# A change to a kernel

A Trainium2 kernel in raw Bass. Each change is traced through the code before it is run; then its result is given, and at the end why.

## The inputs

From the reference program:

~~~python
D_MODEL = 1024
BATCH = 1
SEQ = 512
DEPTH = 1
GRID_W = 64
CTX_LEN = 256
CONV_W = 1024
CONV_K = 3
N_HEADS = 16
HEAD_DIM = 64
ATTN_W = N_HEADS * HEAD_DIM
WIN_ROWS_MAX = 8
WIN_COLS = 16
ROPE_BASE = 10000.0
EPS = 1e-6
N_BRANCH = 2
IN_SIZES = [CONV_W] * 4 + [ATTN_W] * 4 + [D_MODEL] * N_BRANCH
IN_COLS = sum(IN_SIZES)
K_OFF = 4 * CONV_W + ATTN_W
V_END = 4 * CONV_W + 3 * ATTN_W
MEM_LEN = 256
N_DIFF_HEADS = 4
DIFF_V_DIM = 2 * HEAD_DIM
N_FOX_HEADS = 8
N_MEM_HEADS = 4
MEM_HEAD_DIM = D_MODEL // N_MEM_HEADS
D_FF = 4 * D_MODEL
N_BUCKETS = 32
MAX_DISTANCE = 128
Q_BLOCK = 128
DIFF_QK_W = N_DIFF_HEADS * 2 * HEAD_DIM
DIFF_V_W = N_DIFF_HEADS * DIFF_V_DIM
FOX_W = N_FOX_HEADS * HEAD_DIM
IN_SPLITS = [DIFF_QK_W, DIFF_QK_W, DIFF_V_W, FOX_W, FOX_W, FOX_W, N_FOX_HEADS, D_MODEL, D_MODEL]
IN_COLS_2 = int(sum(IN_SPLITS))
IN_OFFSETS = [int(v) for v in np.cumsum(IN_SPLITS)[:-1]]
_drawn_inputs = setup_inputs
def setup_inputs(seed=0):
    out = dict(first_inputs(seed))
    for name, value in second_inputs(seed + 1).items():
        if name != "x":
            out[name + "_2"] = value
    return out
def setup_inputs(seed=0):
    import zlib
    import numpy as np
    out = dict(_drawn_inputs(seed))
    spreads = {}
    factors = {'conv_b': 7.726,
     'rpb': 8.0,
     'lambda_q1_2': 8.0,
     'lambda_k1_2': 3.715,
     'lambda_q2_2': 3.159,
     'g_subln_2': 8.0,
     'g_mix_2': 3.924,
     'g_mem_q_2': 8.0,
     'g_mem_kv_2': 8.0,
     'g_mlp_2': 8.862,
     'g_final_2': 8.749}
    for name, (base, spread) in spreads.items():
        noise = np.random.default_rng([zlib.crc32(name.encode()), seed]).standard_normal(out[name].shape)
        drawn = base * np.exp(spread * noise) if base else spread * noise
        out[name] = __import__('jax').numpy.asarray(drawn.astype(out[name].dtype))
    for name, factor in factors.items():
        out[name] = (out[name] * factor).astype(out[name].dtype)
    return out
~~~

## The kernel

This version passes the check below. Parts that the changes do not touch are left out, as marked.

~~~python
import concourse.bass as bass
from concourse import mybir
from contextlib import ExitStack
import math
import numpy as np
D = 1024
SEQ = 512
KT = D // 128
GW, GR = 64, 8
CTX = 256
WIN = 16
JW = 256
# ... lines 13 to 17 left out
PHASES = [("V", 4, 24), ("QK", 8, 24), ("CONV", 16, 32), ("ZB", 8, 12), ("GO", 16, 32),
          ("WO", 4, 8), ("MKV", 8, 16), ("FL", 1, 1), ("V2", 4, 16), ("DQK", 4, 8), ("FQK", 4, 8),
          ("GO2", 12, 32), ("WO2", 4, 8), ("QM", 4, 8), ("OM", 4, 8), ("MLP", 32, 64)]
JB, GB = {}, {}
# ... lines 22 to 26 left out
P_PRE, P_POST, P_BMOD, P_CW, P_CB = 0, 8, 16, 40, 64
# ... lines 28 to 30 left out
class Chain:
    def __init__(self, eng, sem):
        self.eng, self.sem, self.n, self.off = eng, sem, 0, 0
    def link(self, ins):
        self.n += 1
        ins.then_inc(self.sem, 1)
        self.eng.wait_ge(self.sem, self.off + self.n)
# ... lines 38 to 45 left out
def build(nc, A, out):
# ... lines 47 to 49 left out
    with ctx:
# ... lines 51 to 55 left out
        wh = sb("wh", [128, 2, KT, JW], f32r)
# ... lines 57 to 100 left out
        cum16, ncum16 = view(rarena, 120, (SEQ,)), view(rarena, 122, (SEQ,))
        sel16 = view(rarena, 124, (8, 128))
        q2, k2, pt2 = qs, ks, [R(112, SEQ), R(116, SEQ)]
# ... lines 104 to 129 left out
        xin, rstd, tmp = [F(20, SEQ), F(22, SEQ)], F(24, SEQ), F(26, SEQ)
# ... lines 131 to 146 left out
        one1 = ones[:, 0:1]
        acc = [ctx.enter_context(nc.psum_tensor(f"acc{n}", [128, SEQ], f32)) for n in range(2)]
        S = [ctx.enter_context(nc.psum_tensor(f"S{n}", [128, SEQ], f32)) for n in range(2)]
# ... lines 150 to 158 left out
        def s_(name):
            if name not in sems:
                sems[name] = sem(name)
            return sems[name]
# ... lines 163 to 180 left out
        def acc_wait_ready(eng, it, per, base):
            eng.wait_ge(s_("acc_ready"), job_no(it, per, base) + 1)
# ... lines 183 to 237 left out
        def _(pe):
            mm = nc.tensor.matmul
            def mm3(o, w, m, start, stop):
                mm(o, w[0], m[0], start=start, stop=False)
                mm(o, w[0], m[1], start=False, stop=False)
                return mm(o, w[1], m[0], start=False, stop=stop)
# ... lines 244 to 260 left out
            def token_group(base, gbase, it, gper, stat, n=JW, rows=KT):
                s = base % 2
                acc_wait_free(pe, it, gper, gbase)
                for k in range(KT):
                    st = stat(k)
                    o = acc[gbase % 2][:, 0:n]
                    mm(o, st[0], wh[:, s, k], start=k == 0, stop=False)
                    mm(o, st[0], wl[:, s, k], start=False, stop=False)
                    last = mm(o, st[1], wh[:, s, k], start=False, stop=k == KT - 1)
                last.then_inc(s_("acc_ready"), 1)
            def norm_sum(bank, src, n=SEQ):
                return mm(bank[:, 0:n], ones[:], src, start=True, stop=True)
# ... lines 273 to 276 left out
            for n in range(9):
                if n < 8:
                    pe.wait_ge(s_(f"wmod_in{n}"), 16)
                    W(pe, "mrow_ready", n - 1)
                    for k in range(KT):
                        last = mm(O[n % 2][0:2, 0:256], silc[:, 2 * k:2 * k + 2], wmod_a[:, k, 256 * n:256 * n + 256],
# ... lines 283 to 312 left out
            mm(S[0][:], relb[0:32], onehot[0:32, 0:SEQ], start=True, stop=True)
            mm(S[1][:, 0:128], relb[0:32], onehot[0:32, SEQ:NDIST], start=True, stop=True)\
# ... lines 315 to 322 left out
                    acc_wait_free(pe, it, 6, g + gi)
                x, w = (h, SEQ) if gi < 2 else (hc, CTX)
                for k in range(k0, k1):
                    last = mm3(acc[(g + gi) % 2][:, 0:w], wt(base % 2, k, min(gi, 1)), at(x, slice(None), k),
                               k == 0, k == KT - 1)
                if k1 == KT:
                    last.then_inc(s_("acc_ready"), 1)
            def scores_nb(it, pc, i, o):
                qb, e, sl = i // 2, i % 2, pc % 2
                if i == 0:
                    pe.wait_ge(s_("rope_lo"), it * 4 + 2 * pc + 2)
                    wait_evacuated(pe, it, 6, GB["QK"] + 3 * pc + 2)
                r = slice(64 * e, 64 * e + 64)
                q = at(qs[sl], r, slice(128 * qb, 128 * qb + 128))
                kk = at(ks[sl], r)
                seam = tuple(t.rearrange("p (c n) -> p c n", n=64)[:, 7::-7, :] for t in kk)
                if qb == 0:
                    sets = [(0, 128, seam), (128, 128, at(kk, slice(None), slice(64, 192)))]
                elif qb == 3:
                    sets = [(0, 128, at(kk, slice(None), slice(320, 448))), (128, 128, seam)]
                else:
                    sets = [(0, 256, at(kk, slice(None), slice(128 * qb - 64, 128 * qb + 192)))]
                for c0, n, m in sets + [(256, 256, at(kcs[sl], r))]:
                    last = mm3(o[:, c0:c0 + n], q, m, True, True)
                return last
            def weighted(o, p, v, w, first, last_block):
                if not first:
                    mm(o[:, 0:w], p[1], v[:, 0:w], start=False, stop=False)
                last = mm(o[:, 0:2 * w], p[0], v, start=first, stop=last_block and not first)
                if first:
                    last = mm(o[:, 0:w], p[1], v[:, 0:w], start=False, stop=last_block)
                return last
            def values_nb(it, pc, i, o, p):
                if i < 0:
                    pc, i = pc - 1, i + 8
                qb, e = i // 2, i % 2
                c0 = it * 512 + (256 * pc + 128 * e)
                for b in range(4):
                    vb = V[:, (qb - 1) % 4 if b == 0 else qb] if b < 2 else Vc[:, b - 2]
                    last = weighted(o, at(p, slice(None), slice(128 * b, 128 * b + 128)),
                                    vb[:, bass.ds(c0, 128)], 64, b == 0, b == 3)
                return last
            def scores_causal(fox):
                def scores(it, pc, i, o):
                    qb, e, sl = i // 2, i % 2, pc % 2
                    n = 128 * (qb + 1)
                    if i == 0:
                        pe.wait_ge(s_("qk2_lo"), 2 * (pc + 4 * fox) + 2)
                    r = slice(64 * e, 64 * e + 64)
                    last = mm3(o[:, 0:n], at(q2[sl], r, slice(128 * qb, n)), at(k2[sl], r, slice(0, n)), True, not fox)
                    if fox:
                        hd = 2 * pc + e
                        mm(o[:, 0:n], sel16[0:16, hd], ncum16[0:16, 0:n], start=False, stop=False)
                        for b in range(qb + 1):
                            last = mm(o[:, 128 * b:128 * b + 128], cum16[0:16, 128 * qb:n], sel16[0:16, hd],
                                      start=False, stop=b == qb)
                    return last
                return scores
            def values_causal(fox):
                def values(it, pc, i, o, p):
                    if i < 0:
                        pc, i = pc - 1, i + 8
                    qb, e = i // 2, i % 2
                    c0, w = (D + 256 * pc + 128 * e, 64) if fox else (256 * pc, 128)
                    for b in range(qb + 1):
                        last = weighted(o, at(p, slice(None), slice(128 * b, 128 * b + 128)),
                                        v2[:, b, c0:c0 + 2 * w], w, b == 0, b == qb)
                    return last
                return values
            def scores_mm(it, pc, i, o):
                if i == 0:
                    pe.wait_ge(s_("qm_lo"), 2 * pc + 2)
                if i == 0 and pc == 0:
                    pe.wait_ge(s_("mkv_back"), 16)
                for t in range(2):
                    last = mm3(o[:, 0:CTX], at(qm[pc % 2], slice(None), t, slice(128 * i, 128 * i + 128)),
                               at(mk, slice(None), 2 * pc + t), t == 0, t == 1)
                return last
            def values_mm(it, pc, i, o, p):
                if i < 0:
                    pc, i = pc - 1, i + 4
                for b in range(2):
                    last = mm3(o[:, 0:256], at(p, slice(None), slice(128 * b, 128 * b + 128)),
                               at(mv, slice(None), b, slice(256 * pc, 256 * pc + 256)), b == 0, b == 1)
                return last
            def attend(s, it, pc, first, last_pair, scores, values, part=None):
                def made(j):
                    return (j >= 0 or not first) and j < s.n
                for i in range(s.n + (4 if last_pair else 0)):
                    g, gh = step_no(s, it, pc, i), step_half(s, it, pc, i)
                    a = i % 2
                    if i < s.n:
                        W(pe, "exp_done", g - 1)
                        scores(it, pc, i, S[a]).then_inc(s_("qk_done"), 1)
                        if part:
                            part(it, pc, i)
                    if made(i - 1):
                        pe.wait_ge(s_("exp_done"), g)
                        W(pe, "plo_done", g - 2)
                        b = 1 - a
                        for c0 in range(0, s.cols((i - 1) % s.n), 128):
                            tr = nc.tensor.transpose(T[b][:, c0:c0 + 128], s.P[b][:, c0:c0 + 128], ident[:])
                        tr.then_inc(s_("t_done"), 1)
                    if s is MM and made(i - 3):
                        b = 1 - a
                        pe.wait_ge(s_(f"o_free{b}"), step_half(s, it, pc, i - 3) + 1)
                        for c0 in range(0, 256, 128):
                            tr = nc.tensor.transpose(O[b][:, 256 + c0:384 + c0], osbm[b][:, c0:c0 + 128], ident[:])
                        tr.then_inc(s_("ot_done"), 1)
# ... lines 432 to 479 left out
            for c in range(4):
# ... lines 481 to 486 left out
                for k in range(KT):
                    s, o = (base + 1) % 2, acc[(g + 2) % 2][0:2, 0:JW]
                    mm(o, silr[:, 0, 2 * k:2 * k + 2], wh[:, s, k], start=k == 0, stop=False)
                    mm(o, silr[:, 0, 2 * k:2 * k + 2], wl[:, s, k], start=False, stop=False)
                    last = mm(o, silr[:, 1, 2 * k:2 * k + 2], wh[:, s, k], start=False, stop=k == KT - 1)
# ... lines 492 to 507 left out
            for c in range(8):
# ... lines 509 to 519 left out
                if c == 6:
                    pe.wait_ge(s_("acc1_done"), KT)
                    norm_sum(S[0], acc_sq[:])
                    for b in range(4):
                        last = mm(S[1][:, b:b + 1], acc_sq[:, 128 * b:128 * b + 128], one1, start=True, stop=True)
                    last.then_inc(s_("sum_done"), 1)
            base, g = JB["FL"], GB["FL"]
# ... lines 527 to 622 left out
        def _(act):
            f = nc.scalar.activation
            ex = Chain(act, s_("act_own"))
# ... lines 626 to 629 left out
            def hi_of(name, it, gper, g, dst, src):
                acc_wait_ready(act, it, gper, g)
# ... lines 632 to 642 left out
            def root(x):
                rms, bank, w = ((rstd_c, S[1], CTX), (rstd_x, S[0], SEQ))[x]
                act.wait_ge(s_("sum0_done"), x + 1)
                f(rms, bank[:, 0:w], ACT.Sqrt, scale=1.0 / D, bias=eps).then_inc(s_("rms0_ready"), 1)
# ... lines 647 to 671 left out
            f(lamt[:, 2:4], lamt[:, 0:2], ACT.Exp).then_inc(s_("lam_exp"), 1)
            act.wait_ge(s_("relt_sum"), 1)
            act.dma_start(t_dram, relt[0:4]).then_inc(s_("relt_out"), 16)
            def load_strips(it, pc):
                for e in range(2):
                    hd = it * 4 + (2 * pc + e)
                    if isinstance(it, int):
                        src = A["rpb"][hd]
                    else:
                        src = A["rpb"][bass.ds(hd, 1)].rearrange("a n -> (a n)")
# ... lines 682 to 689 left out
            def kc_hi(it, pc):
                g = GB["QK"] + 3 * pc + 2
                acc_wait_ready(act, it, 6, g)
# ... lines 693 to 696 left out
            def attend(s, it, pc, first, last_pair, extra=None):
                def made(j):
                    return (j >= 0 or not first) and j < s.n
                for i in range(s.n + (4 if last_pair else 0)):
                    g = step_no(s, it, pc, i)
                    a, b = i % 2, 1 - i % 2
                    if i < s.n:
# ... lines 704 to 706 left out
                        f(s.P[a][:, 0:n], S[a][:, 0:n], ACT.Exp, bias=negmax[:, cc:cc + 1],
# ... lines 708 to 713 left out
                    if s is NB and a == 0 and made(i - 4) and made(i - 3):
                        o = ot_no(s, it, pc, i)
                        act.wait_ge(s_("ot_done"), o + 1)
                        qb = (i // 2 - 2) % 4
                        if qb == 0:
                            W(act, "o_spilled", it * 32 + 16 * pc)
                        f(stage[:, 128 * qb:128 * qb + 128], O[1][:, 256:384], ACT.Copy).then_inc(s_("ot_free"), 1)
                        if qb == 3:
# ... lines 722 to 728 left out
                    if s is FX and a == 0 and made(i - 4) and made(i - 3):
                        o = ot_no(s, it, pc, i)
                        act.wait_ge(s_("ot_done"), o + 1)
                        qb, pr = (i // 2 - 2) % 4, pc - 1 if i < 4 else pc
                        f(oab2[:, :, 0, pr, 128 * qb:128 * qb + 128], O[1][:, 256:512].rearrange("p (x n) -> p x n", x=2), ACT.Copy)\
# ... lines 734 to 740 left out
                    if made(i - 2) and not (s is DF and a == 1):
# ... lines 742 to 754 left out
                        f(dst, O[a][:, 0:w], ACT.Copy, scale=rinv[:, cc:cc + 1])\
# ... lines 756 to 775 left out
            with act.Fori(0, 4) as it:
                for c in range(4):
                    split_hi(act, it, 4, JB["CONV"] + c + 1)
                    for t in range(2):
                        g = GB["CONV"] + 2 * c + t
                        if c == 0:
                            acc_wait_ready(act, it, 8, g)
                            free_acc(f(c_t[:, t], acc[g % 2][:], ACT.Copy), g)
                        if c == 1:
                            wait_evacuated(act, it, 8, g)
                            f(y_t[:, t], u_t[:, t], ACT.Identity, bias=par[:, bass.ds(it * 2 + (P_CB + t), 1)],
                              scale=par[:, bass.ds(it * 2 + (P_CW + 8 + t), 1)]).then_inc(s_("tap_ready"), 1)
                        if c == 3:
                            acc_wait_ready(act, it, 8, g)
                            f(sg_t[:, t], acc[g % 2][:], ACT.Sigmoid).then_inc(s_("zsig_ready"), 1)
                    if c == 2:
                        acc_wait_ready(act, it, 8, GB["CONV"] + 5)
# ... lines 793 to 800 left out
            for c in range(4):
                split_hi(act, 0, 2, JB["ZB"] + 2 * c + 1)
                for t in range(2):
                    g = GB["ZB"] + 3 * c + t
                    if t == 1:
                        acc_wait_ready(act, 0, 2, g)
                        split_hi(act, 0, 2, JB["ZB"] + 2 * c + 2)
                    acc_wait_ready(act, 0, 2, g)
# ... lines 809 to 816 left out
                acc_wait_ready(act, 0, 2, GB["ZB"] + 3 * c + 2)
                W(act, "gcol_done", c)
                free_acc(f(grow[0:2], acc[(GB["ZB"] + 3 * c + 2) % 2][0:2, 0:JW], ACT.Copy), GB["ZB"] + 3 * c + 2)
            with act.Fori(0, 4) as it:
                for c in range(4):
                    split_hi(act, it, 4, JB["GO"] + c + 1)
                    for t in range(2):
                        g = GB["GO"] + 2 * c + t
                        if c in (0, 2):
                            acc_wait_ready(act, it, 8, g)
                            free_acc(f((ga_t, gb_t)[c // 2][:, t], acc[g % 2][:], ACT.Sigmoid), g)
                    if c == 1:
                        acc_wait_ready(act, it, 8, GB["GO"] + 3)
# ... lines 830 to 835 left out
            for m in range(KT):
# ... lines 837 to 840 left out
                    for k in range(KT):
                        W(act, "accm_done", k)
                        f(sqm, mem[:, k], ACT.Square).then_inc(s_("sqm_ready"), 1)
                if m == 4:
                    act.wait_ge(s_("summ_done"), 1)
                    f(rstd_m, S[1][:, 0:CTX], ACT.Sqrt, scale=1.0 / D, bias=eps).then_inc(s_("rmsm_ready"), 1)
                if m == 6:
                    for k in range(KT):
                        act.wait_ge(s_("hmf_ready"), k + 1)
                        f(hm[0][:, k], mem[:, k], ACT.Copy).then_inc(s_("hm_hi"), 1)
                if m == 7:
                    act.wait_ge(s_("accm_done"), KT)
                g = GB["WO"] + m
                acc_wait_ready(act, 0, 2, g)
                f(nat_out(y[:, m]), nat(acc[g % 2][:]), ACT.Copy, scale=gtp[:, m:m + 1]).then_inc(s_("y_ready"), 1)
                act.wait_ge(s_("y_ready"), m + 1)
                W(act, "accy_done", m)
                free_acc(f(nat_out(sq), nat(acc[g % 2][:]), ACT.Square), g)
            act.wait_ge(s_("hm_ready"), KT)
            for k in range(2):
                act.dma_start(xin[k], A["x_natural"][:, k]).then_inc(s_(f"xin{k}"), 16)
            def x1_tile(k):
                act.wait_ge(s_("x1_ready"), k + 1)
                f(h2[0][:, k], y[:, k], ACT.Copy, scale=par[:, P_MIX + k:P_MIX + k + 1]).then_inc(s_("h2_hi"), 1)
                W(act, "acc1_done", k)
                f(sq, y[:, k], ACT.Square).then_inc(s_("sq1_ready"), 1)
                if k < 6:
                    act.dma_start(xin[k % 2], A["x_natural"][:, k + 2]).then_inc(s_(f"xin{k % 2}"), 16)
            for c in range(8):
                split_hi(act, 0, 2, JB["MKV"] + c + 1)
                for t in range(2):
                    g = GB["MKV"] + 2 * c + t
                    dst = mk[0][:, 2 * c + t] if c < 4 else mv[0][:, t, 256 * (c - 4):256 * (c - 4) + 256]
                    hi_of("mkv_hi", 0, 2, g, dst, acc[g % 2][:, 0:256])
                if c == 0:
                    act.wait_ge(s_("sum_done"), 1)
                    f(rstd, S[0][:], ACT.Sqrt, scale=1.0 / D, bias=eps).then_inc(s_("rms_ready"), 1)
                if 1 <= c < 5:
                    x1_tile(2 * c - 2)
                    x1_tile(2 * c - 1)
                if c == 4:
                    wait_evacuated(act, 0, 2, GB["MKV"] + 7)
                    act.dma_start(mkv_dram[:, 0:16 * 256], mkv_all[:, 0:16 * 256]).then_inc(s_("mkv_spilled"), 16)
                if c == 5:
                    act.dma_start(x_dram, y).then_inc(s_("x_spilled"), 16)
                if c == 6:
                    act.wait_ge(s_("sum_done"), 2)
                    f(rstd, S[0][:], ACT.Sqrt, scale=1.0 / D, bias=eps).then_inc(s_("rms_ready"), 1)
                    f(rcol, S[1][:, 0:4], ACT.Sqrt, scale=1.0 / D, bias=eps).then_inc(s_("rms_ready"), 1)
            for t in range(2):
# ... lines 891 to 904 stand in the diff
                    n = 128 if c < 2 else 64
# ... lines 906 to 918 stand in the diff
                    for n, dst in ((0, cum16), (2, ncum16)):
                        act.dma_start(dst[0:8].bitcast(f32), cumst[n][0:8].bitcast(f32)).then_inc(s_("cum_in"), 16)
                        act.dma_start(dst[8:16].bitcast(f32), cumst[n + 1][0:8].bitcast(f32)).then_inc(s_("cum_in"), 16)
            act.wait_ge(s_("cum_in"), 64)
            act.wait_ge(s_("x_spilled"), 16)
            def load_strip2(n):
                src = bass.AP(t_dram.tensor, n * NDIST, [[1, 128], [1, SEQ]])
                act.dma_start(strip2[n % 2], src).then_inc(s_(f"strip2_in{n % 2}"), 16)
            load_strip2(0)
            load_strip2(1)
            act.dma_start(cmask, A["cmask"]).then_inc(s_("attn2_in"), 16)
            act.dma_start(gsub, A["gsub"]).then_inc(s_("attn2_in"), 16)
            def qk2_hi(n, x):
                wait_evacuated(act, 0, 2, GB["DQK"] + 2 * n + x)
                f((q2, k2)[x][n % 2][0], tmp, ACT.Copy).then_inc(s_("qk2_hi"), 1)
            split_hi(act, 0, 2, JB["DQK"] + 1)
            qk2_hi(0, 0)
            qk2_hi(0, 1)
            def extra2(fox):
                def extra(it, pc, i):
                    n = pc + 4 * fox + 1
                    if i == 1:
                        act.wait_ge(s_("acc_ready"), GB["DQK"] + 2 * n)
                        if n < 8:
                            split_hi(act, 0, 2, JB["DQK"] + n + 1)
                    if i == 3 and n < 8:
                        qk2_hi(n, 0)
                    if i == 6 and n < 8:
                        qk2_hi(n, 1)
                    if not fox and i == 0 and pc in (1, 2):
                        act.wait_ge(s_("bias_done"), DF.g0 + 8 * pc)
                        load_strip2(pc + 1)
                return extra
            def square_sub(pc, qb):
                act.wait_ge(s_("o_free1"), step_half(DF, 0, pc, 2 * qb + 1) + 1)
                t = 4 * qb + pc
                W(act, "subsq_done", 4 * pc + qb)
                f(subsq, odiff[:, t], ACT.Square, accum_out=ssum[:, t:t + 1]).then_inc(s_("subsq_done"), 1)
            def extra_diff(it, pc, i):
                extra2(0)(it, pc, i)
                if pc and i < 8 and i % 2:
                    square_sub(pc - 1, i // 2)
            def extra_fox(it, pc, i):
                extra2(1)(it, pc, i)
                if pc == 0 and i < 4:
                    square_sub(3, i)
                    if i == 3:
                        act.wait_ge(s_("subsq_done"), 16)
                        f(srst, ssum, ACT.Sqrt, scale=1.0 / 128, bias=eps).then_inc(s_("srms_ready"), 1)
            for pc in range(4):
                attend(DF, 0, pc, pc == 0, pc == 3, extra_diff)
# ... lines 970 to 985 left out
            def stream(name, job, group, n, gain):
# ... lines 987 to 989 left out
                f(xg[0][:, n], y[:, n], ACT.Copy, scale=par[:, gain + n:gain + n + 1]).then_inc(s_("xg_hi"), 1)
# ... lines 991 to 999 left out
            f(rstd, S[0][:], ACT.Sqrt, scale=1.0 / D, bias=eps).then_inc(s_("rms_ready"), 1)
            def qm_hi(n, x):
                wait_evacuated(act, 0, 2, GB["QM"] + 2 * n + x)
                f(qm[n % 2][0][:, x], tmp, ACT.Copy).then_inc(s_("qm_hi"), 1)
# ... lines 1004 to 1015 left out
            def up(it, per, gper, c, jb, gb, done0):
                split_hi(act, it, per, jb + c + 1)
                if done0 == 0 and c == 0:
                    act.wait_ge(s_("sum_done"), 4)
                    f(rstd, S[0][:], ACT.Sqrt, scale=1.0 / D, bias=eps).then_inc(s_("rms_ready"), 1)
# ... lines 1021 to 1023 left out
            def down(it, per, gper, c, jb, gb):
                split_hi(act, it, per, jb + c + 1)
                for t in range(2):
                    acc_wait_ready(act, it, gper, gb + 2 * c + t)
# ... lines 1028 to 1045 left out
            f(rstd, S[0][:], ACT.Sqrt, scale=1.0 / D, bias=eps).then_inc(s_("rms_ready"), 1)
        @block.vector
        def _(v):
            own = Chain(v, s_("dve_own"))
            link = own.link
            tt, stt, ts = nc.vector.tensor_tensor, nc.vector.scalar_tensor_tensor, nc.vector.tensor_scalar
            MUL, ADD, SUB, MAX, MIN = ALU.mult, ALU.add, ALU.subtract, ALU.max, ALU.min
            def lo(dst, src, hi):
                return tt(dst, src, hi.bitcast(f32), SUB)
            def vec(col, n=1):
                return par[:, col:col + n]
            def reciprocal_of(sem_value, t):
                v.wait_ge(s_("rms_ready"), sem_value)
                link(nc.vector.reciprocal(t, t))
# ... lines 1060 to 1075 left out
            link(nc.vector.reciprocal(rstd_c, rstd_c))
            for k in range(KT):
                last = tt(ctx0[:, k], ctx0[:, k], rstd_c, MUL)
            link(last)
            v.wait_ge(s_("rms0_ready"), 2)
            link(nc.vector.reciprocal(rstd_x, rstd_x))
            for k in range(KT):
                last = tt(x0[:, k], x0[:, k], rstd_x, MUL)
            link(last)
# ... lines 1085 to 1088 left out
            link(last)
            for s, ax in ((1, mod_ac), (0, mod_ax)):
                last = stt(ax, mods[:, 8:16, s], 1.0, vec(P_PRE, 8), ADD, MUL)
            link(last)
# ... lines 1093 to 1117 left out
            link(tt(lamv[:, 0:2], lamv[:, 0:2], lamv[:, 2:4], MUL))
            nc.vector.tensor_reduce(lamt[:, 0:2], lamv[:, 0:2], axis=AX.X, op=ADD).then_inc(s_("lam_sum"), 1)
            v.wait_ge(s_("lam_exp"), 1)
            link(stt(nlam, lamt[:, 3:4], LAMBDA_INIT, lamt[:, 2:3], SUB, SUB))
# ... lines 1122 to 1129 left out
            def rope(it, pc, x):
                g = GB["QK"] + 3 * pc + x
                W(v, "rope_lo", it * 4 + (2 * pc + x))
                acc_wait_ready(v, it, 6, g)
# ... lines 1134 to 1142 left out
            def attend(s, it, pc, first, last_pair, extra=None):
                def made(j):
                    return (j >= 0 or not first) and j < s.n
                for i in range(s.n + (4 if last_pair else 0)):
# ... lines 1147 to 1165 left out
                    if made(i - 1):
                        n, cc = s.cols((i - 1) % s.n), (i - 1) % s.n % 8
                        v.wait_ge(s_("exp_done"), g)
                        if s is DF and b == 1:
                            link(nc.vector.reciprocal(rinv[:, cc:cc + 1], rowsum[:, cc:cc + 1]))
# ... lines 1171 to 1175 left out
                    if s is FX and a == 0 and made(i - 4) and made(i - 3):
                        qb, pr = (i // 2 - 2) % 4, pc - 1 if i < 4 else pc
                        v.wait_ge(s_("ot_hi"), ot_no(s, it, pc, i) - 32 + 1)
                        cols = slice(128 * qb, 128 * qb + 128)
# ... lines 1180 to 1187 left out
                    if s is DF and a == 1 and made(i - 2):
# ... lines 1189 to 1193 left out
                        link(stt(od, O[1][:, 0:128], r, osb2[(j // 2) % 2], MUL, ADD))
# ... lines 1195 to 1219 left out
            with v.Fori(0, 4) as it:
                own.loop(it, 4)
                for c in range(4):
                    split_job(v, it, 4, JB["CONV"] + c + 1)
                    g = GB["CONV"] + 2 * c
                    if c == 0:
                        acc_wait_ready(v, it, 8, g + 1)
                    for t in range(2):
                        if c == 1:
                            wait_evacuated(v, it, 8, g - 2 + t)
                            acc_wait_ready(v, it, 8, g + t)
                            free_acc(tt(u_t[:, t], acc[(g + t) % 2][:], c_t[:, t], MUL), g + t)
                        if c == 2:
# ... lines 1233 to 1237 left out
                            link(stt(yy[:, 1:GR], u[:, SEQ - GR:SEQ - 1], w0, yy[:, 1:GR], MUL, ADD))
                            stt(yy[:, 0:SEQ - GR], u[:, GR:], w2, yy[:, 0:SEQ - GR], MUL, ADD)
                            link(stt(yy[:, SEQ - GR:SEQ - 1], u[:, 1:GR], w2, yy[:, SEQ - GR:SEQ - 1], MUL, ADD))
                            acc_wait_ready(v, it, 8, g + t)
# ... lines 1242 to 1268 left out
            with v.Fori(0, 4) as it:
                for c in range(4):
                    split_job(v, it, 4, JB["GO"] + c + 1)
                    g = GB["GO"] + 2 * c
                    if c % 2 == 0:
                        acc_wait_ready(v, it, 8, g + 1)
                        continue
                    for t in range(2):
                        wait_evacuated(v, it, 8, g - 2 + t)
                        acc_wait_ready(v, it, 8, g + t)
# ... lines 1279 to 1289 left out
            link(tt(gtp, gcol, vec(P_BMOD + 16, 8), ADD))
            tt(gtp, gtp, vec(P_POST, 8), MUL).then_inc(s_("gtp_ready"), 1)
            for c in range(4):
                split_job(v, 0, 2, JB["WO"] + c + 1)
                if c == 2:
                    v.wait_ge(s_("rmsm_ready"), 1)
                    link(nc.vector.reciprocal(rstd_m, rstd_m))
# ... lines 1297 to 1302 left out
                acc_wait_ready(v, 0, 2, GB["WO"] + 2 * c + 1)
            def x1_tile(k):
                if k < KT:
                    link(tt(y[:, k], y[:, k], rstd, MUL))
                    v.wait_ge(s_(f"xin{k % 2}"), 16 * (k // 2 + 1))
                    tt(y[:, k], y[:, k], xin[k % 2], ADD).then_inc(s_("x1_ready"), 1)
                if k > 0:
                    k -= 1
                    v.wait_ge(s_("h2_hi"), k + 1)
                    stt(h2[1][:, k], y[:, k], vec(P_MIX + k), h2[0][:, k].bitcast(f32), MUL, SUB).then_inc(s_("h2_ready"), 1)
                    v.wait_ge(s_("sq1_ready"), k + 1)
                    if k == 0:
                        nc.vector.tensor_copy(acc_sq, sq).then_inc(s_("acc1_done"), 1)
                    else:
                        v.wait_ge(s_("acc1_done"), k)
                        tt(acc_sq, acc_sq, sq, ADD).then_inc(s_("acc1_done"), 1)
            for c in range(8):
                if c == 0 or c > 4:
                    v.wait_ge(s_("lo_done"), JB["MKV"] + c + 1)
                    split_job(v, 0, 2, JB["MKV"] + c + 1)
                for t in range(2):
                    g = GB["MKV"] + 2 * c + t
                    v.wait_ge(s_("mkv_hi"), 2 * c + t + 1)
                    d = (mk[0][:, 2 * c + t], mk[1][:, 2 * c + t]) if c < 4 else \
                        tuple(p[:, t, 256 * (c - 4):256 * (c - 4) + 256] for p in mv)
                    free_acc(lo(d[1], acc[g % 2][:, 0:256], d[0]), g)
                if c == 0:
                    reciprocal_of(1, rstd)
                if 1 <= c < 5:
                    x1_tile(2 * c - 2)
                    x1_tile(2 * c - 1)
                if c == 5:
                    x1_tile(KT)
                if c == 7:
                    reciprocal_of(2, rstd)
                    v.wait_ge(s_("rms_ready"), 3)
                    nc.vector.reciprocal(rcol, rcol).then_inc(s_("rcol_ready"), 1)
            split_job(v, 0, 2, JB["FL"] + 1)
            z, m0, cum = fl_t[0][0:8], fl_t[2][0:8], fl_t[3][0:8]
            g = GB["FL"]
            acc_wait_ready(v, 0, 2, g)
            free_acc(tt(z, acc[g % 2][0:8], rstd[0:8], MUL), g)
            wait_evacuated(v, 0, 2, g)
            link(ts(z, z, par[0:8, P_BF:P_BF + 1], None, ADD))
            ts(m0, z, 0.0, None, MIN).then_inc(s_("fl_ready"), 1)
            for c in range(4):
                split_job(v, 0, 2, JB["V2"] + c + 1)
                for b in range(4):
                    g = GB["V2"] + 4 * c + b
                    v.wait_ge(s_("v_hi"), 24 + 4 * c + b + 1)
# ... lines 1353 to 1359 stand in the diff
                    link(nc.vector.memset(z, 1.0))
                    nc.vector.tensor_tensor_scan(cum, z, m0, 0.0, MUL, ADD).then_inc(s_("cum_ready"), 1)
                    v.wait_ge(s_("cum_hi"), 2)
                    lo(cumst[1][0:8], cum, cumst[0][0:8]).then_inc(s_("cum_lo"), 1)
                    stt(cumst[3][0:8], cum, -1.0, cumst[2][0:8].bitcast(f32), MUL, SUB).then_inc(s_("cum_lo"), 1)
            def qk2_sum(n, x):
                g = GB["DQK"] + 2 * n + x
                W(v, "qk2_lo", 2 * n + x)
                acc_wait_ready(v, 0, 2, g)
                free_acc(stt(tmp, acc[g % 2][:], (0.125, 1.0)[x], rstd, MUL, MUL), g)
            def qk2_lo(n, x):
                v.wait_ge(s_("qk2_hi"), 2 * n + x + 1)
                p = (q2, k2)[x][n % 2]
                lo(p[1], tmp, p[0]).then_inc(s_("qk2_lo"), 1)
            split_job(v, 0, 2, JB["DQK"] + 1)
            for x in range(2):
                qk2_sum(0, x)
                qk2_lo(0, x)
# ... lines 1378 to 1388 stand in the diff
            def extra_fox(it, pc, i):
                extra2(1)(it, pc, i)
                if pc == 0 and i == 3:
                    v.wait_ge(s_("srms_ready"), 1)
                    v.wait_ge(s_("attn2_in"), 32)
                    link(nc.vector.reciprocal(srst, srst))
                    link(ts(srst, srst, 1.0 - LAMBDA_INIT, None, MUL))
                    scale_sub(0)
                if i % 2 and (pc or i > 3) and i < 11:
                    scale_sub(4 * pc + i // 2 - 1)
            def scale_sub(u):
                t = 4 * (u % 4) + u // 4
                stt(odiff[:, t], odiff[:, t], srst[:, t:t + 1], gsub, MUL, MUL).then_inc(s_("sub_ready"), 1)
            for pc in range(4):
                attend(FX, 0, pc, pc == 0, pc == 3, extra_fox)
            v.wait_ge(s_("lo_done"), JB["GO2"] + 1)
            with v.Fori(0, 2) as it:
                for c in range(6):
                    split_job(v, it, 6, JB["GO2"] + c + 1)
                    mp, g = c // 3, GB["GO2"] + 8 * (c // 3) + 2 * (c % 3)
                    if c % 3 < 2:
                        for t in range(2):
                            gate = (ga_t, gb_t)[c % 3][:, t]
                            acc_wait_ready(v, it, 16, g + t)
                            free_acc(tt(gate, acc[(g + t) % 2][:], rstd, MUL), g + t)
                        continue
                    for u in range(4):
                        e, t = u % 2, u // 2
                        v.wait_ge(s_("gate2_ready"), it * 8 + (4 * mp + 2 * e + t + 1))
                        acc_wait_ready(v, it, 16, g + u)
                        free_acc(tt((ya_t, yb_t)[e][:, t], acc[(g + u) % 2][:], (ga_t, gb_t)[e][:, t], MUL), g + u)
                    for t in range(2):
                        wait_evacuated(v, it, 16, g + 2 + t)
                        tt(ya_t[:, t], ya_t[:, t], yb_t[:, t], ADD).then_inc(s_("mf2_ready"), 1)
                    for t in range(2):
                        v.wait_ge(s_("merged2_hi"), it * 4 + (2 * mp + t + 1))
                        m = bass.ds(it * 4 + (2 * mp + t), 1)
                        lo(merged[1][:, m].rearrange("p a n -> p (a n)"), ya_t[:, t],
                           merged[0][:, m].rearrange("p a n -> p (a n)")).then_inc(s_("merged2_ready"), 1)
            def add_stream(it, gper, g, n):
                acc_wait_ready(v, it, gper, g)
                free_acc(tt(y[:, n], acc[g % 2][:], y[:, n], ADD), g)
            def stream(name, n, gain, made0):
                if n % 2 == 0:
                    split_job(v, 0, 2, JB[name] + n // 2 + 1)
                g = GB[name] + n
                add_stream(0, 2, g, n)
                wait_evacuated(v, 0, 2, g)
                v.wait_ge(s_("xg_hi"), made0 + n + 1)
                stt(xg[1][:, n], y[:, n], vec(gain + n), xg[0][:, n].bitcast(f32), MUL, SUB).then_inc(s_("xg_ready"), 1)
# ... lines 1439 to 1443 left out
            def qm_tile(n, x):
                g = GB["QM"] + 2 * n + x
                acc_wait_ready(v, 0, 2, g)
                W(v, "qm_lo", 2 * n + x)
                free_acc(stt(tmp, acc[g % 2][:], 1.0 / 16, rstd, MUL, MUL), g)
                v.wait_ge(s_("qm_hi"), 2 * n + x + 1)
                lo(qm[n % 2][1][:, x], tmp, qm[n % 2][0][:, x]).then_inc(s_("qm_lo"), 1)
# ... lines 1451 to 1462 left out
            def up(it, per, gper, c, jb, gb, done0):
# ... lines 1464 to 1466 left out
                for t in range(2):
                    g = gb + 2 * c + t
                    W(v, "act_ready", it * 8 + (done0 + 2 * c + t) - 1)
                    acc_wait_ready(v, it, gper, g)
# ... lines 1471 to 1491 left out
            link(nc.vector.reciprocal(rstd, rstd))
# ... lines 1493 to 1495 left out
        def _(gp):
            gt = nc.gpsimd.tensor_tensor
            MUL, ADD, SUB = ALU.mult, ALU.add, ALU.subtract
            nc.gpsimd.memset(ones[:], 1.0).then_inc(s_("consts_ready"), 1)
            nc.gpsimd.memset(eps, EPS).then_inc(s_("consts_ready"), 1)
            gp.wait_ge(s_("consts_ready"), 1)
            gp.wait_ge(s_("consts_ready"), 2)
            nc.gpsimd.affine_select(out=ident[:], in_=ones[:], compare_op=ALU.is_equal, fill=0.0, base=0,
                                    pattern=[[-1, 128]], channel_multiplier=1).then_inc(s_("consts_ready"), 1)
            split_job(gp, 0, 2, 0)
            gp.wait_ge(s_("h_ready"), KT)
# ... lines 1507 to 1510 left out
            def rope_sum(it, pc, x):
                r = it * 4 + (2 * pc + x)
                g = GB["QK"] + 3 * pc + x
                gp.wait_ge(s_("rope_cos"), r + 1)
                wait_evacuated(gp, it, 6, g)
                gt(rope_b, rope_b, sin_q if x == 0 else sin_t, MUL).then_inc(s_("rope_sin"), 1)
                gp.wait_ge(s_("rope_sin"), r + 1)
                gt(rope_a, rope_a, rope_b, ADD).then_inc(s_("rope_sum"), 1)
            def rope_lo(it, pc, x):
                gp.wait_ge(s_("rope_hi"), it * 4 + (2 * pc + x) + 1)
                p = (qs, ks)[x][pc % 2]
                gt(p[1], rope_a, p[0].bitcast(f32), SUB).then_inc(s_("rope_lo"), 1)
            def bias(it, pc, i):
                if i == 8:
                    pc, i = pc + 1, 0
                qb, e, a = i // 2, i % 2, i % 2
                if i == 0:
                    gp.wait_ge(s_(f"strip_in{pc % 2}"), it * 32 + 32 * (pc // 2 + 1))
                W(gp, "bias_done", step_no(NB, it, pc, i) - 1)
                kind = (0, 1, 1, 2)[qb]
                rev = strip[:, 2 * (pc % 2) + e].rearrange("p (u v) -> p u v", v=15)[:, ::-1, 7::-1]
                gt(bm[a].rearrange("p (u v) -> p u v", v=GR), rev, wmask[:, kind].rearrange("p (u v) -> p u v", v=GR), ADD)\
                    .then_inc(s_("bm_done"), 1)
            gp.wait_ge(s_("rope_in"), 48)
            for x in range(2):
                rope_sum(0, 0, x)
                rope_lo(0, 0, x)
            gp.wait_ge(s_("wmask_in"), 16)
            gp.wait_ge(s_("lam_sum"), 1)
            bias(0, 0, 0)
            gp.wait_ge(s_("lo_done"), JB["QK"] + 2)
            def body(it, pc, last):
                for i in range(8):
                    if not (last and i == 7):
                        bias(it, pc, i + 1)
                    if last:
                        continue
                    if i == 1:
                        gp.wait_ge(s_("acc_ready"), it * 6 + (GB["QK"] + 3 * (pc + 1)))
                        split_job(gp, it, 2, JB["QK"] + pc + 2)
                    if i in (2, 5):
                        rope_sum(it, pc + 1, i // 3)
                    if i in (3, 6):
                        rope_lo(it, pc + 1, i // 3 - 1)
            body(0, 0, False)
            with gp.Fori(0, 3) as it:
                for pc in (1, 2):
                    body(it, pc, False)
            body(0, 7, True)
            def add_square(name, n, dst, src):
                if n == 0:
                    nc.gpsimd.tensor_copy(dst, src).then_inc(s_(name), 1)
                else:
                    gp.wait_ge(s_(name), n)
                    gt(dst, dst, src, ADD).then_inc(s_(name), 1)
            for n in range(KT):
                if n == 2:
                    for k in range(KT):
                        gp.wait_ge(s_("sqm_ready"), k + 1)
                        add_square("accm_done", k, rstd_m, sqm)
                wait_evacuated(gp, 0, 2, GB["WO"] + n)
                add_square("accy_done", n, acc_sq, sq)
            for c in range(1, 5):
                gp.wait_ge(s_("acc_ready"), GB["MKV"] + 2 * c)
                gp.wait_ge(s_("lo_done"), JB["MKV"] + c + 1)
                split_job(gp, 0, 2, JB["MKV"] + c + 1)
            gp.wait_ge(s_("lo_done"), JB["DQK"] + 2)
# ... lines 1578 to 1583 stand in the diff
                    gp.wait_ge(s_("sqx_ready"), KT * i + n + 1)
                    add_square(name, n, acc_sq, sq)
def _pair_cols(w, cols):
    w = w.reshape(KT, 128, -1, 128)
    return [np.concatenate([w[:, :, a], w[:, :, b]], axis=-1).transpose(1, 0, 2) for a, b in cols]
def _layout(i):
    win, win2 = np.asarray(i["w_in"][0]), np.asarray(i["w_in_2"][0])
    def seq(first, n):
        return [(first + 2 * j, first + 2 * j + 1) for j in range(n)]
    def square(w, n=4):
        return _pair_cols(np.asarray(w), seq(0, n))
    gate = square(np.asarray(i["w_mod"][0])[:, 2 * D:])
    jobs = _pair_cols(win, seq(48, 4))
    jobs += _pair_cols(win, [(32 + p, 40 + p) for p in range(8)])
    for p in range(4):
        jobs += _pair_cols(win, [(t + 2 * p, t + 2 * p + 1) for t in (8, 16, 0, 24)])
    for p, job in enumerate(_pair_cols(win, seq(56, 4))):
        jobs += [job, gate[p]]
    oc, oa = square(i["w_out_conv"][0]), square(i["w_out_attn"][0])
    ga, gb = _pair_cols(win, seq(64, 4)), _pair_cols(win, seq(72, 4))
    for p in range(4):
        jobs += [ga[p], oc[p], gb[p], oa[p]]
    jobs += square(i["w_o"][0]) + square(i["w_kv_mem_2"][0], 8)
    fl = np.zeros((KT, 128, JW), np.float32)
    fl[:, :, 0:8] = win2[:, 3072:3080].reshape(KT, 128, 8)
    jobs += [fl.transpose(1, 0, 2)]
    jobs += _pair_cols(win2[:, :3072], seq(8, 2)) + _pair_cols(win2[:, :3072], seq(20, 2))
    jobs += _pair_cols(win2[:, :3072], [(p, 4 + p) for p in range(4)] + [(12 + p, 16 + p) for p in range(4)])
    gates = np.ascontiguousarray(win2[:, 3080:])
    ga, gb = _pair_cols(gates, seq(0, 4)), _pair_cols(gates, seq(8, 4))
    both = np.concatenate([np.asarray(i["w_diff_out_2"][0]), np.asarray(i["w_fox_out_2"][0])], axis=0)
    both = square(both)
    for p in range(4):
        jobs += [ga[p], gb[p], both[p]]
    jobs += square(i["w_o_2"][0]) + square(i["w_q_mem_2"][0]) + square(i["w_o_mem_2"][0])
    w1, w2 = np.asarray(i["w1_2"][0]), np.asarray(i["w2_2"][0])
    for q in range(4):
        jobs += _pair_cols(w1, seq(8 * q, 4)) + square(w2[1024 * q:1024 * q + 1024])
    assert len(jobs) == NJ, (len(jobs), NJ)
    def feat(t):
        return np.asarray(t).T.reshape(KT, 128, -1).transpose(1, 0, 2)
    def vecs(t):
        return np.asarray(t).reshape(-1, 128).T
    x = np.asarray(i["x"][0])
    grid = x.reshape(GR, GW, D).transpose(1, 0, 2).reshape(SEQ, D)
    par = np.zeros((128, NPAR), np.float32)
    for col, t in ((P_PRE, i["pre_g"]), (P_POST, i["post_g"]), (P_BMOD, i["b_mod"]), (P_CW, i["conv_w"]),
                   (P_CB, i["conv_b"]), (P_MIX, i["g_mix_2"]), (P_MQ, i["g_mem_q_2"]), (P_MKV, i["g_mem_kv_2"]),
                   (P_MLP, i["g_mlp_2"]), (P_FIN, i["g_final_2"])):
        t = vecs(t)
# ... lines 1634 to 1649 left out
    for n, qb in enumerate((0, 1, 3)):
        qc = 16 * qb + np.arange(128) // GR
        kc = 16 * qb - 8 + np.arange(256) // GR
# ... lines 1653 to 1664 left out
    arrays = {
        "w": np.stack(jobs), "par": par, "ctx": feat(i["ctx"][0]), "x_grid": feat(grid), "x_natural": feat(x),
        "mem": feat(i["mem_2"][0]), "wmod": np.asarray(i["w_mod"][0])[:, :2 * D].reshape(KT, 128, -1).transpose(1, 0, 2),
        "rpb": strips.reshape(16, 720), "lam": np.broadcast_to(lam, (128, 256)), "rel_bias": np.asarray(i["rel_bias_2"]),
        "gsub": np.broadcast_to(np.asarray(i["g_subln_2"][0]), (128, 128)),
# ... lines 1670 to 1683 left out
~~~

## The check

Each version is built for the chip and then run in the instruction-level simulator with its race detector on. The run must end, and the outputs must be finite and agree with the reference within bounds. A version can fail by a data race, a semaphore race, a deadlock, NaN or inf, wrong values, a read of memory that it has not written, or a refusal by the build. The simulator fills memory that was never written with NaN and refuses most reads of bytes that still belong to an earlier tile.

## Change 1, to the kernel above

~~~diff
--- before.py
+++ after.py
@@ -891,14 +891,15 @@
                 wait_evacuated(act, 0, 2, GB["MKV"] + 14 + t)
             act.dma_start(mkv_dram[:, 16 * 256:], mkv_all[:, 16 * 256:]).then_inc(s_("mkv_spilled"), 16)
             split_hi(act, 0, 2, JB["FL"] + 1)
-            act.wait_ge(s_("fl_ready"), 1)
             z, az, lf = fl_t[0][0:8], fl_t[1][0:8], fl_t[3][0:8]
-            ex.link(f(az, z, ACT.Abs))
-            ex.link(f(az, az, ACT.Exp, scale=-1.0))
-            f(az, az, ACT.Ln, bias=one1[0:8]).then_inc(s_("lnf_ready"), 1)
             act.wait_ge(s_("rcol_ready"), 1)
             for c in range(4):
                 split_hi(act, 0, 2, JB["V2"] + c + 1)
+                if c == 1:
+                    act.wait_ge(s_("fl_ready"), 1)
+                    ex.link(f(az, z, ACT.Abs))
+                    ex.link(f(az, az, ACT.Exp, scale=-1.0))
+                    f(az, az, ACT.Ln, bias=one1[0:8]).then_inc(s_("lnf_ready"), 1)
                 for b in range(4):
                     g = GB["V2"] + 4 * c + b
                     acc_wait_ready(act, 0, 2, g)
@@ -906,13 +907,13 @@
                     f(head_parts(v2[:, b, 512 * c:512 * c + 512], n, 0), acc[g % 2][:, 0:256].rearrange("p (h n) -> p h n", n=n),
                       ACT.Copy, scale=rcol[:, b:b + 1])\
                         .then_inc(s_("v_hi"), 1)
-                if c == 0:
+                if c == 1:
                     act.wait_ge(s_("mkv_spilled"), 32)
                     act.dma_start(fl_sel[0:16], A["sel"]).then_inc(s_("sel_in"), 16)
                     act.wait_ge(s_("cum_ready"), 1)
                     f(cumst[0][0:8], lf, ACT.Copy).then_inc(s_("cum_hi"), 1)
                     f(cumst[2][0:8], lf, ACT.Copy, scale=-1.0).then_inc(s_("cum_hi"), 1)
-                if c == 1:
+                if c == 2:
                     act.wait_ge(s_("sel_in"), 16)
                     f(sel16[0:16], fl_sel[0:16], ACT.Copy).then_inc(s_("sel_ready"), 1)
                     act.wait_ge(s_("cum_lo"), 2)
@@ -1353,7 +1354,7 @@
                     n, t = 128 if c < 2 else 64, v2[:, b, 512 * c:512 * c + 512]
                     free_acc(stt(head_parts(t, n, 1), acc[g % 2][:, 0:256].rearrange("p (h n) -> p h n", n=n),
                                  rcol[:, b:b + 1], head_parts(t, n, 0).bitcast(f32), MUL, SUB), g)
-                if c == 0:
+                if c == 1:
                     v.wait_ge(s_("lnf_ready"), 1)
                     v.wait_ge(s_("fl_ready"), 1)
                     tt(m0, m0, fl_t[1][0:8], SUB)
@@ -1378,11 +1379,8 @@
             def extra2(fox):
                 def extra(it, pc, i):
                     n = pc + 4 * fox + 1
-                    if n < 8:
-                        if i in (2, 5):
-                            qk2_sum(n, i // 3)
-                        if i in (3, 6):
-                            qk2_lo(n, i // 3 - 1)
+                    if n < 8 and i in (2, 5):
+                        qk2_sum(n, i // 3)
                 return extra
             for pc in range(4):
                 attend(DF, 0, pc, pc == 0, pc == 3, extra2(0))
@@ -1578,6 +1576,10 @@
             for n in range(1, 8):
                 gp.wait_ge(s_("acc_ready"), GB["DQK"] + 2 * n)
                 split_job(gp, 0, 2, JB["DQK"] + n + 1)
+                for x in range(2):
+                    gp.wait_ge(s_("qk2_hi"), 2 * n + x + 1)
+                    p = (q2, k2)[x][n % 2]
+                    gt(p[1], tmp, p[0].bitcast(f32), SUB).then_inc(s_("qk2_lo"), 1)
             for i, name in enumerate(("acc2_done", "acc3_done", "acc4_done")):
                 gp.wait_ge(s_("sum_done"), i + 2)
                 for n in range(KT):
~~~

### Trace

1. The hunks, in order.
 - Act, FL block: `fl_ready` wait, Abs, Exp and Ln on `fl_t[0]`, `fl_t[1]` move from before the V2 loop into c == 1, after `split_hi` of job V2+2. `lnf_ready` still gets one increment.
 - Act, V2 tail: the `sel_in` DMA, `cum_ready` wait and `cum_hi` copies move from c == 0 to c == 1; the `sel16` copy, `cum_lo` wait and `cum_in` DMAs move from c == 1 to c == 2.
 - Vector, V2 tail: the `lnf_ready` wait, the subtract into `m0`, memset of `z`, scan and `cumst` residues move from c == 0 to c == 1.
 - Vector, `extra2`: `qk2_lo` for n = 1..7 goes; `qk2_sum` at i = 2 and 5 stays.
 - Gpsimd, DQK loop: two subtracts per n into `p[1]`, reading `tmp` and `p[0]`, each waiting on `qk2_hi` and raising `qk2_lo`.

2. Moved Abs/Exp/Ln. Could Act wait for an `fl_ready` that Vector raises later? Vector does `ts(m0, z, 0.0, None, MIN).then_inc(s_("fl_ready"), 1)` before its V2 loop, after the FL group and a `link`ed add. Nothing in that prefix needs a V2 action of Act except the split of job FL+1, whose `split_hi` Act issues before the loop. `rcol_ready`, for which Act now waits first, is raised in the Vector's MKV c == 7, still earlier. No cycle.

3. The chain in c == 1. Act orders Abs, Exp and Ln with `ex.link`, then raises `lnf_ready`. Vector runs its four c == 1 residues, each waiting `v_hi` 24+4+b+1, that is 29 to 32. Act raises these in its b loop after the Ln. Vector then meets `lnf_ready` 1, subtracts, sets `z` to 1.0 and scans. Does the memset of `z` overtake Act's Abs reading `z`? Abs completed before Exp through the link, and Ln completed before `lnf_ready`; Vector waits that before the memset. Closed by `v.wait_ge(s_("lnf_ready"), 1)`.

4. The return trip. Act's c == 1 tail waits `cum_ready` 1 after issuing `v_hi` 32. Vector needs only 32 to reach the scan, so Act's wait is met. Act copies `lf` into `cumst[0]` and `cumst[2]`, raising `cum_hi` to 2; Vector waits 2, writes `cumst[1]` and `cumst[3]`, raising `cum_lo` to 2; Act waits 2 at the c == 2 tail. Before that Act runs c == 2's four evacuations, which need groups GB V2+8..11; PE needs the banks freed by Vector's c == 2 residues, which follow its c == 1 tail. Vector's c == 1 tail needs Act's `lnf_ready` and `cum_hi`, both issued before Act's c == 2. The order is acyclic.

5. Does the Vector still meet c == 2's job split in time? `split_job(v, 0, 2, JB["V2"] + c + 1)` at c == 2 follows the Act's `split_hi` for V2+3, which Act issues after its c == 1 tail. Both engines go through the same order of jobs, so the split is delayed but not blocked.

6. Is `sel16` or `cum16` read before it is written, now that both come one turn later? The four `cum_in` DMAs are issued at c == 2, and `act.wait_ge(s_("cum_in"), 64)` stands after the loop. With four DMAs of 16, 64 means all landed. The fox scores wait `qk2_lo` 2(pc+4)+2, at least 10. That count needs `qk2_hi` 9 and 10, which Act issues long after the `cum_in` wait. The `sel16` copy precedes them too, and its `sel_ready` increment survives. Closed for the first fox pair.

7. Names. `lf` and `z` are bound before the loop; `n` is shadowed by `for n, dst` in the c == 2 tail, but `n = 128 if c < 2 else 64` rebinds it inside the b loop. What else lies under `fl_t`, `fl_sel` and `cumst` is in left-out lines; the `mkv_spilled` 32 wait still precedes the `sel` load and the `cumst` copies.

8. New gpsimd subtract, legality. `gt(p[1], tmp, p[0].bitcast(f32), SUB)` takes SBUF operands only, the same form as `rope_lo` on the same buffers, since `q2, k2` are `qs, ks`. The Trainium skill's PSUM page bars GpSimd from PSUM; `tmp` is `F(26, SEQ)`, not a bank. The subtraction formerly had the same operands through `lo`. Values keep their meaning.

9. Who orders `tmp` for gpsimd? Take n = 1, x = 0. Vector at pair 0, i = 2 waits `qk2_lo` 2, writes `tmp` and frees the accumulator group. Act at i = 3 calls `wait_evacuated` for DQK+2, copies `tmp` into `p[0]` and raises `qk2_hi` to 3. Gpsimd waits `2 * n + x + 1` = 3, so both the Vector write of `tmp` and the Act write of `p[0]` are complete. It raises `qk2_lo` to 3. Vector at i = 5 does `W(v, "qk2_lo", 2 * n + x)` = 3 before overwriting `tmp`. That closes write after read. Then x = 1: Act at i = 6 raises `qk2_hi` to 4, gpsimd raises `qk2_lo` to 4, and PE's pair 1 waits 2·1+2 = 4.

10. Middle and last trips: n = 4 waits `qk2_hi` 9 and 10, raising `qk2_lo` to 9 and 10, which fox pair 0 needs (10). n = 7 waits 15 and 16, raising 16, which fox pair 3 needs (2·7+2 = 16). At n = 8 `n < 8` stops Vector and Act, and `range(1, 8)` stops gpsimd. The counts agree.

11. Two engines now raise `qk2_lo`: Vector twice for n = 0, gpsimd from the third. Can a wait be met by the wrong increment? The first gpsimd increment needs `qk2_hi` 3, which needs the Vector's sum for n = 1, which stands behind `qk2_lo` 2. The Vector increments are therefore complete before the gpsimd one. Gpsimd's later ones alternate strictly, each through Vector's wait, Act, and `qk2_hi`. No ambiguity.

12. Overwriting `p[1]` while PE reads the pair two back? Slot n % 2 was read by the scores of pair n−2. Act reaches i = 3 of pair n−1 only after taking exponentials of its earlier steps, and thus of all pair n−2's scores. Act's copy into `p[0]` needs the same order, and gpsimd comes after that copy through `qk2_hi`. The Act attend's exact wait lines are partly left out; the dependency of Exp on `S[a]` shows it.

13. Does holding gpsimd up starve the weight split? At n gpsimd waits `acc_ready` DQK+2n, splits job DQK+n+1, then handles both subtracts. For n = 1 the split needs Act's `split_hi` at pair 0, i = 1. For n = 2 gpsimd is free after pair 0, i = 6, and the split is due at pair 1, i = 1. Act's i = 3 and i = 6 copies do not await the split of the next job, and PE's next part needs it only in the next pair. At n = 7 job DQK+8 is GO2's first; Vector waits for it after the fox loop. No cycle; gpsimd's `sum_done` work comes after n = 7.

14. Consecutive gpsimd subtracts: x = 0 and x = 1 write different buffers on the same partitions, so the Q7 warning about reading another core's partitions does not bite. `tmp`'s next user, `qm_tile`, writes it on Vector after the fox attend, whose `exp_done` waits follow scores that waited `qk2_lo` 16. Ordered.

15. Weighing: the riskiest new access is gpsimd's read of `tmp` against Vector's next write, closed by `W(v, "qk2_lo", 2 * n + x)`. The forget-gate chain moves on both engines together. What remains is unseen aliasing under `fl_t` and `tmp`. The forecast is a pass.

Verdict before the run: it passes the check (chance of passing: 85 in 100).

### Result

The version failed with a data race.

~~~text
RaceCondition: Single-core race (core 0)
WRITE(wh) without proper synchronization with prior op READ(wh) which is PE instruction #4933, but this WRITE is only synchronized with PE instructions through #4931.
Prior Instruction I-4026 :  PE Matmult out=[dt.float32@acc0_set:[[512, 128], [1, 512]]] in=[dt.float32r@rarena_set+20480:[[32768, 128], [1, 512]], dt.float32r@wh_set:[[4096, 128], [1, 128]]] start_tensor_calc=False stop_tensor_calc=False tile_size=(128, 128) tile_position=(0, 0) 
Current Instruction I-10011 : ACT Activation wait:S[raw_loaded0]>=544 out=[dt.float32r@wh_set:[[4096, 128], [1, 2048]]] in=[dt.float32@raw_set:[[4096, 128], [1, 2048]], 0, 1, 0] func=ActivationFunctionType.Copy  update:S[hi_done]++1
~~~

## Trying a fix

Act writes slot 0 of `wh` before PE has finished reading it. The wait `raw_loaded0` >= 544 is 34 loads of 16; summing `PHASES` puts the 34th even job at 66, `JB["V2"] + 1`, split by Act at c == 0. Slot 0 still holds job 64, FL. The FL group is number 148, hence `acc0`, where prior read #4933 writes. Act's last PE wait covers MKV only, likely #4931. Before the change, `act.wait_ge(s_("fl_ready"), 1)` preceded that split, and Vector raises `fl_ready` only after FL's `acc_ready`. Moving the wait into c == 1 put it after the overwrite. The repair must order FL's matmuls before the c == 0 split. Restoring the wait alone does that and keeps the former ordering for c == 0's evacuations too; Abs, Exp and Ln stay moved.

~~~diff
--- before.py
+++ after.py
@@ -892,4 +892,5 @@
             act.dma_start(mkv_dram[:, 16 * 256:], mkv_all[:, 16 * 256:]).then_inc(s_("mkv_spilled"), 16)
             split_hi(act, 0, 2, JB["FL"] + 1)
+            act.wait_ge(s_("fl_ready"), 1)
             z, az, lf = fl_t[0][0:8], fl_t[1][0:8], fl_t[3][0:8]
             act.wait_ge(s_("rcol_ready"), 1)
@@ -897,5 +898,4 @@
                 split_hi(act, 0, 2, JB["V2"] + c + 1)
                 if c == 1:
-                    act.wait_ge(s_("fl_ready"), 1)
                     ex.link(f(az, z, ACT.Abs))
                     ex.link(f(az, az, ACT.Exp, scale=-1.0))
~~~

With the wait back, Vector's `fl_ready` follows its wait on FL's `acc_ready`, so every FL read of `wh` precedes the job 66 write. The wait adds no cycle: it stood there in the passing kernel, after `split_hi` of job 65. Counts stay as they were. The race stopped the run before the moved gate chain and gpsimd's new `tmp` reads were checked; their printed orders hold, but aliasing in left-out lines could hide a second fault. Chance of passing: 86 in 100.

The patched version passed the check.

The run confirms that the restored wait cures the race and that no second fault shows in the simulator; the patched version was not run on a chip. The patch gives up the later `fl_ready` wait and orders slightly more than PE's reads need, since it also awaits Vector's add and clamp. That `JB` and `GB` are running sums of `PHASES` is a guess at left-out lines. The body of `split_hi` and FL's matmuls are left out too; that they write and read slot 0 of `wh` is taken from the message. No other printed place needs mending.

## Why change 1 failed

A slot of `wh` may be refilled only after the matmuls of the job two before have finished. Before the change, the `fl_ready` wait proved this for FL; the remaining `rcol_ready` is raised before Vector waits for FL's `acc_ready`. A chip could be harmed too: the Trainium skill's big-picture page says engines run in parallel, ordered only through semaphores, so FL's weights can be overwritten while TensorE reads them.

The trace in hindsight. Step 2 fell short. Its "No cycle" is true, but it took the moved `fl_ready` wait only as a deadlock question and never asked what else the wait had ordered. Step 5 looked only at c == 2's split, again for blocking ("delayed but not blocked"), and no step asked which matmuls still read the slot that c == 0's split overwrites.

The printed code shows the need: `s = base % 2` selects one of two slots. Elsewhere Act waits for a finished group before splitting: in ZB `acc_wait_ready(act, 0, 2, g)` precedes `split_hi(act, 0, 2, JB["ZB"] + 2 * c + 2)`, and `extra2` waits `acc_ready` before its split. Step 2 itself noted that `rcol_ready` is raised earlier than `fl_ready`.

Step 15 named the new Pool read of `tmp` as the riskiest access. The patched version passes with that read untouched; the risk lay in the moved wait, so "What remains is unseen aliasing" was false. The counts in steps 3, 9 and 10 recount correctly.

To carry over. When a wait moves later, list the instructions between its old place and its new one. For each that overwrites a buffer, name what still orders it after the last reads of the old contents; in a two-slot weight buffer these are the matmuls of the job two before.
